# A change to a kernel

A Trainium2 kernel in Tile for eight cores. Each change is traced through the code before it is run; then its result is given, and at the end why.

## The inputs

From the reference program:

~~~python
D_MODEL = 1024
BATCH = 1
SEQ = 256
DEPTH = 1
N_ATTN_HEADS = 8
ATTN_HEAD_DIM = 64
ATTN_WIDTH = N_ATTN_HEADS * ATTN_HEAD_DIM
MOBA_BLOCK = 256
MOBA_TOPK = 3
Q_BLOCK = 128
GMLP_GROUPS = 8
GMLP_GROUP_DIM = 64
GMLP_WIDTH = GMLP_GROUPS * GMLP_GROUP_DIM
GMLP_CHUNK = 128
IN_SPLITS = (ATTN_WIDTH, 2 * ATTN_WIDTH, 3 * ATTN_WIDTH,
             3 * ATTN_WIDTH + GMLP_WIDTH, 3 * ATTN_WIDTH + 2 * GMLP_WIDTH,
             3 * ATTN_WIDTH + 2 * GMLP_WIDTH + D_MODEL)
IN_COLS = 3 * ATTN_WIDTH + 2 * GMLP_WIDTH + 2 * D_MODEL
PEER_HEADS = 8
PEER_N_KEYS = 128
PEER_N_EXPERTS = PEER_N_KEYS * PEER_N_KEYS
PEER_QUERY_DIM = 256
PEER_HALF = PEER_QUERY_DIM // 2
PEER_TOPK = 16
PEER_TOKEN_BLOCK = 128
ALPHA = float((2.0 * DEPTH) ** 0.25)
BETA = float((8.0 * DEPTH) ** -0.25)
LN_EPS = 1e-5
kernel_name = 'moba_gmlp_peer_deepnorm_adaln_block'
_drawn_inputs = setup_float32
def setup_float32(seed: int = 0) -> dict:
    key = jax.random.key(0)
    ks = jax.random.split(key, 24)
    L, D = DEPTH, D_MODEL
    nrm = lambda k, shape, s: jax.random.normal(k, shape, jnp.float32) * s
    return {
        'x': nrm(ks[0], (BATCH, SEQ, D), 1.0),
        'c': nrm(ks[1], (BATCH, D), 1.0),
        'w_cond': nrm(ks[2], (L, D, 6 * D), 0.2 * D ** -0.5),
        'b_cond': nrm(ks[3], (L, 6 * D), 0.01),
        'w_in': nrm(ks[4], (L, D, IN_COLS), D ** -0.5),
        'w_attn_up': nrm(ks[5], (L, ATTN_WIDTH, D), ATTN_WIDTH ** -0.5),
        'w_gmlp_up': nrm(ks[6], (L, GMLP_WIDTH, D), GMLP_WIDTH ** -0.5),
        'w_out': nrm(ks[7], (L, D, D), BETA * D ** -0.5),
        'sgu_ln_g': 1.0 + nrm(ks[8], (L, GMLP_GROUPS, GMLP_GROUP_DIM), 0.02),
        'sgu_ln_b': nrm(ks[9], (L, GMLP_GROUPS, GMLP_GROUP_DIM), 0.02),
        'w_spatial': nrm(ks[10], (L, GMLP_GROUPS, GMLP_CHUNK, GMLP_CHUNK), 0.5 * GMLP_CHUNK ** -0.5),
        'b_spatial': 1.0 + nrm(ks[11], (L, GMLP_GROUPS, GMLP_CHUNK), 0.02),
        'ln1_g': 1.0 + nrm(ks[12], (L, D), 0.02),
        'ln1_b': nrm(ks[13], (L, D), 0.02),
        'w_peer_q': nrm(ks[14], (L, D, PEER_HEADS * PEER_QUERY_DIM), D ** -0.5),
        'peer_sub_keys': nrm(ks[15], (L, PEER_HEADS, 2, PEER_N_KEYS, PEER_HALF), PEER_HALF ** -0.5),
        'peer_u': nrm(ks[16], (L, PEER_N_EXPERTS, D), D ** -0.5),
        'peer_v': nrm(ks[17], (L, PEER_N_EXPERTS, D), BETA),
        'ln2_g': 1.0 + nrm(ks[18], (L, D), 0.02),
        'ln2_b': nrm(ks[19], (L, D), 0.02),
    }
def setup_float32(seed=0):
    import zlib
    import numpy as np
    out = dict(_drawn_inputs(seed))
    spreads = {}
    factors = {'sgu_ln_g': 15.884,
     'sgu_ln_b': 17.181,
     'b_spatial': 3.417,
     'ln2_g': 24.55,
     'ln2_b': 23.992}
    for name, (base, spread) in spreads.items():
        noise = np.random.default_rng([zlib.crc32(name.encode()), seed]).standard_normal(out[name].shape)
        drawn = base * np.exp(spread * noise) if base else spread * noise
        out[name] = __import__('jax').numpy.asarray(drawn.astype(out[name].dtype))
    for name, factor in factors.items():
        out[name] = (out[name] * factor).astype(out[name].dtype)
    return out
def setup_inputs():
    return {k: jnp.asarray(v).astype(jnp.bfloat16) for k, v in setup_float32(0).items()}
~~~

## The kernel

This version passes the check below.

~~~python
import ml_dtypes
import numpy as np
from concourse import mybir, bass
AX = ("core_a", "core_b", "hbm")
RG = [list(range(8))]
BF = mybir.dt.bfloat16
H = mybir.dt.float16
F32 = mybir.dt.float32
I32 = mybir.dt.int32
ALU = mybir.AluOpType
ACT = mybir.ActivationFunctionType
X_AXIS = mybir.AxisListType.X
ALPHA = float(2.0 ** 0.25)
EPS = 1e-5
NC = 60
def input_shard_spec():
    return {
        "c": (None, AX),
        "w_cond": (None, AX, None),
        "w_attn_up": (None, None, AX),
        "w_gmlp_up": (None, None, AX),
        "sgu_ln_g": (None, AX, None),
        "sgu_ln_b": (None, AX, None),
        "w_spatial": (None, AX, None, None),
        "b_spatial": (None, AX, None),
        "w_out": (None, AX, None),
        "w_peer_q": (None, None, AX),
        "peer_sub_keys": (None, AX, None, None, None),
        "peer_u": (None, AX, None),
        "peer_v": (None, AX, None),
    }
def _bias():
    q = np.arange(128)
    bias = np.full((8, 128, 384), -1e30, np.float32)
    for h in range(8):
        sl = 2.0 ** -(h + 1)
        for tile, off, nk in ((0, 0, 128), (1, 128, 256)):
            t = q[:, None] + 128 * tile
            k = np.arange(nk)[None, :]
            bias[h, :, off:off + nk] = np.where(t >= k, -sl * (t - k), -1e30)
    return bias.astype(ml_dtypes.bfloat16)
def _codes():
    code = [b for b in range(16)]
    code += [a * 16 + b for a in (1, 2, 3) for b in range(8)]
    code += [a * 16 + b for a in (4, 5, 6, 7) for b in range(3)]
    code += [a * 16 for a in range(8, 16)]
    assert len(code) == NC
    need = {a * 16 + b for a in range(16) for b in range(16) if (a + 1) * (b + 1) <= 16}
    assert need <= set(code)
    return code
def _consts():
    p = np.arange(128)
    ident = np.eye(128, dtype=np.float32)
    selm = (np.arange(136)[None, :] == 7 + 8 * (p[:, None] % 16)).astype(np.float32)
    qm = np.where(p[:, None] // 8 == p[None, :] // 8, 1.0 / 1024, 0.0).astype(np.float32)
    cd = np.broadcast_to(np.array(_codes(), dtype=np.float32), (128, NC))
    f = np.concatenate([selm, qm, cd], axis=1).astype(ml_dtypes.bfloat16)
    return ident.astype(ml_dtypes.bfloat16), f
def kernel(tc, ins, outs):
    nc = tc.nc
    V, S, G, T, Y = nc.vector, nc.scalar, nc.gpsimd, nc.tensor, nc.sync
    out = outs[0]
    id_np, cf_np = _consts()
    bias_t = nc.inline_tensor(_bias(), name="alibi_bias")
    id_t = nc.inline_tensor(id_np, name="const_id")
    cf_t = nc.inline_tensor(cf_np, name="const_f")
    SYNC = mybir.DependencyInfo(mybir.DependencyClass.Sync, mybir.DependencyReason.DATA)
    def after(inst, other):
        tc.add_manual_dep(inst.ins, other.ins.name, SYNC, reason="issue order of bulk loads")
        return inst
    from contextlib import ExitStack
    with ExitStack() as es:
        P1 = es.enter_context(tc.sbuf_pool(name="persist", bufs=1))
        UR = es.enter_context(tc.sbuf_pool(name="uraw", bufs=7))
        OH = es.enter_context(tc.sbuf_pool(name="oh", bufs=2))
        PSA = es.enter_context(tc.psum_pool(name="psa", bufs=2))
        PSW = es.enter_context(tc.psum_pool(name="psw", bufs=1))
        PSU = es.enter_context(tc.psum_pool(name="psu", bufs=2))
        PSB = es.enter_context(tc.psum_pool(name="psb", bufs=3))
        def sb(name, shape, dt, tag=None):
            return P1.tile(shape, dt, name=name, tag=tag or name)
        def ps(name, shape, dt=F32):
            return PSA.tile(shape, dt, name=name, tag="psa")
        def psu(name, shape, dt=F32):
            return PSU.tile(shape, dt, name=name, tag="psu")
        def psb(name, shape, dt=F32):
            return PSB.tile(shape, dt, name=name, tag="psb")
        modp1 = sb("modp1", [128, 16], F32)
        modp2 = [sb(f"modp2{j}", [128, (8, 24)[j]], F32) for j in range(2)]
        modr1 = sb("modr1", [128, 8, 16], F32)
        modr2 = [sb(f"modr2{j}", [128, 8, (8, 24)[j]], F32) for j in range(2)]
        cat = sb("cat", [128, 256], H)
        catr = sb("catr", [128, 8, 256], H)
        mrg = sb("mrg", [128, 256], H)
        h2 = sb("h2", [128, 8, 32], H)
        h2r = sb("h2r", [128, 8, 8, 32], H)
        info = [sb(f"info{h}", [48, 128], H) for h in range(2)]
        infor = [sb(f"infor{h}", [128, 3, 16], H) for h in range(2)]
        gs = [sb("gs0", [128, 8, 16, 16], H)]
        gr = [sb(f"gr{h}", [128, 8, 16, 16], H) for h in range(2)]
        pp = [sb(f"pp{h}", [128, 1024], H) for h in range(2)]
        pr0 = gr[0][:].rearrange("p s a b -> p (s a b)")[:, 0:1024].rearrange("p (s d) -> p s d", s=8)
        pr1 = [sb(f"pr1{i}", [128, n], H) for i, n in enumerate((512, 384, 128))]
        fin = [sb(f"fin{h}", [128, 128], BF) for h in range(2)]
        finr = [sb(f"finr{h}", [64, 8, 256], BF) for h in range(2)]
        shared = [modr1, catr, h2r] + modr2 + infor + gr + pr1 + finr
        cT = sb("cT", [128, 1], BF)
        S.dma_start(out=cT[:], in_=ins["c"][0].unsqueeze(1))
        x_sb = sb("x_sb", [128, 2, 1024], BF, "xw0")
        xd = ins["x"][0]
        Y.dma_start(out=x_sb[:, 0, :], in_=xd[0:128, :])
        Y.dma_start(out=x_sb[:, 1, :], in_=xd[128:256, :])
        wc = sb("wc", [128, 6144], BF, "big")
        S.dma_start(out=wc[:, 0:2048], in_=ins["w_cond"][0][:, 0:2048])
        identb = sb("identb", [128, 128], BF)
        Y.dma_start(out=identb[:], in_=id_t[:, :])
        vrow = sb("vrow", [16, 128], BF)
        Y.dma_start(out=vrow[:], in_=ins["b_cond"][0][0:2048].rearrange("(a p) -> a p", p=128))
        pid = Y.partition_id()
        wsrc = sb("wsrc", [128, 512], H)
        V.memset(wsrc[:], 0.0)
        onesb = sb("onesb", [1, 64], BF)
        G.memset(onesb[:], 1.0)
        negh = sb("negh", [128, 2], F32)
        G.memset(negh[:], -0.5)
        epst = sb("epst", [128, 1], F32)
        G.memset(epst[:], EPS)
        onesm = sb("onesm", [128, 128], BF)
        G.memset(onesm[:], 1.0 / 1024)
        ones1 = sb("ones1", [128, 128], BF)
        G.memset(ones1[:], 1.0)
        scr = sb("scr", [128, 1], F32)
        idq = sb("idq", [16, 16], BF)
        oneq = sb("oneq", [1, 16], BF)
        def rsqrt(o, v, n):
            V.tensor_scalar(o, v, EPS, None, op0=ALU.add)
            G.tensor_tensor(o, o, negh[:, 0:n], op=ALU.pow)
        cc = es.enter_context(tc.collective(replica_groups=RG, shared_outs=[t[:] for t in shared], sems=24))
        sem = cc.sems
        nx = [0]
        def xchg(dst, src, **kw):
            k = nx[0]
            nx[0] += 1
            inc = cc.remote_dma_broadcast_einops(dst, src, remote_sem=sem[k], **kw)
            cc.wait_inc(sem[k], inc, acquire=[dst])
        es.enter_context(tc.manual_schedule(engines={mybir.EngineType.PE, mybir.EngineType.DVE, mybir.EngineType.Activation, mybir.EngineType.Pool, mybir.EngineType.SP}))
        G.memset(idq[:], 0.25)
        G.affine_select(idq[:], idq[:], pattern=[[-1, 16]], compare_op=ALU.is_ge, fill=0.0, base=0, channel_multiplier=1)
        G.affine_select(idq[:], idq[:], pattern=[[1, 16]], compare_op=ALU.is_ge, fill=0.0, base=0, channel_multiplier=-1)
        G.memset(oneq[:], 0.0)
        G.memset(oneq[:, 8:16], 0.25)
        S.activation(scr[:], epst[:], ACT.Gelu)
        cth = sb("cth", [128, 1], F32)
        S.activation(cth[:], cT[:], ACT.Tanh, scale=0.5)
        cs = sb("cs", [128, 1], H)
        wsp = sb("wsp", [128, 128], BF)
        S.dma_start(out=wsp[:], in_=ins["w_spatial"][0, 0])
        bsp = sb("bsp", [1, 128], BF)
        sgb = sb("sgb", [128, 2, 64], BF)
        S.dma_start(out=bsp[:], in_=ins["b_spatial"][0])
        pwm = PSW.tile([128, 512], F32, name="pwm")
        def warm(n):
            for _ in range(n):
                T.matmul(pwm[:], wsrc[:, 0:128], wsrc[:], start=True, stop=True)
        for _ in range(4):
            T.matmul(pwm[:], wsrc[:, 0:128], x_sb[:, 1, 0:512], start=True, stop=True)
        vt8 = sb("vt8", [128, 48], F32)
        vg = sb("vg", [128, 16], F32)
        win = ins["w_in"][0].rearrange("(k p) c -> p k c", p=128)
        wqk = sb("wqk", [128, 8, 128], BF, "wqkd")
        wgu = sb("wgu", [128, 8, 64], BF)
        wvg = sb("wvg", [128, 8, 128], BF, "wvg_sE")
        wga = sb("wga", [128, 8, 128], BF, "wga_gt2r")
        wgg = sb("wgg", [128, 8, 128], BF, "wgg_x1z")
        Y.dma_start(out=wvg[:, :, 0:64], in_=win[:, :, bass.ds(pid * 64 + 1024, 64)])
        Y.dma_start(out=wvg[:, :, 64:128], in_=win[:, :, bass.ds(pid * 64 + 2048, 64)])
        xn = sb("xn", [128, 2, 1024], H, "xw1")
        st = sb("st", [128, 2, 2, 6], F32)
        mv = sb("mv", [128, 2, 2], F32)
        rs = sb("rs", [128, 2], F32)
        def xstats(i):
            for j in range(2):
                V.bn_stats(st[:, i, j, :], x_sb[:, i, 512 * j:512 * j + 512])
        def xaggr(i):
            V.bn_aggr(mv[:, i, :], st[:, i].rearrange("p a b -> p (a b)"))
            rsqrt(rs[:, i:i + 1], mv[:, i, 1:2], 1)
        def xnorm(i):
            V.tensor_scalar(xn[:, i, :], x_sb[:, i, :], mv[:, i, 0:1], rs[:, i:i + 1], op0=ALU.subtract, op1=ALU.mult)
        identh = sb("identh", [128, 128], H)
        xstats(0)
        V.scalar_tensor_tensor(cs[:], cth[:], 1.0, cT[:], op0=ALU.add, op1=ALU.mult)
        V.bn_aggr(mv[:, 0, :], st[:, 0].rearrange("p a b -> p (a b)"))
        V.bn_stats(st[:, 1, 0, :], x_sb[:, 1, 0:512])
        rsqrt(rs[:, 0:1], mv[:, 0, 1:2], 1)
        V.bn_stats(st[:, 1, 1, :], x_sb[:, 1, 512:1024])
        V.bn_aggr(mv[:, 1, :], st[:, 1].rearrange("p a b -> p (a b)"))
        rsqrt(rs[:, 1:2], mv[:, 1, 1:2], 1)
        S.copy(identh[:], identb[:])
        pm1 = psu("pm1", [128, 16])
        for j in range(16):
            T.matmul(pm1[:, j:j + 1], wc[:, 128 * j:128 * j + 128], cs[:], start=(j == 0), stop=False, skip_group_check=True)
        T.matmul(pm1[:], vrow[:], idq[:], start=False, stop=False, skip_group_check=True)
        pm1_mm = T.matmul(pm1[:], ones1[0:1, :], oneq[:], start=False, stop=True, skip_group_check=True)
        warm(2)
        V.tensor_scalar(modp1[:], pm1[:], 0.5, None, op0=ALU.mult)
        xchg(modr1[:], modp1[:], repeat="R p f -> S p R f")
        xnorm(0)
        xnorm(1)
        Y.dma_start(out=wqk[:, :, 0:64], in_=win[:, :, bass.ds(pid * 64, 64)])
        after(Y.dma_start(out=wqk[:, :, 64:128], in_=win[:, :, bass.ds(pid * 64 + 512, 64)]), pm1_mm)
        bias = sb("bias", [128, 384], BF)
        Y.dma_start(out=wgu[:], in_=win[:, :, bass.ds(pid * 64 + 1536, 64)])
        Y.dma_start(out=bias[:], in_=bias_t[bass.ds(pid, 1), :, :].rearrange("a p f -> p (a f)"))
        Y.dma_start(out=wga[:], in_=win[:, :, bass.ds(pid * 128 + 2560, 128)])
        Y.dma_start(out=sgb[:, 0, :], in_=ins["sgu_ln_g"][0].broadcast_to([128, 64]))
        Y.dma_start(out=sgb[:, 1, :], in_=ins["sgu_ln_b"][0].broadcast_to([128, 64]))
        Y.dma_start(out=wgg[:], in_=win[:, :, bass.ds(pid * 128 + 3584, 128)])
        def load_wc(j):
            return Y.dma_start(out=wc[:, 2048 + 1024 * j:3072 + 1024 * j], in_=ins["w_cond"][0][:, 2048 + 1024 * j:3072 + 1024 * j])
        load_wc(0)
        wup = sb("wup", [128, 8, 128], BF, "wup_s2")
        Y.dma_start(out=wup[0:64], in_=ins["w_attn_up"][0].rearrange("(r p) c -> p r c", p=64))
        Y.dma_start(out=wup[64:128], in_=ins["w_gmlp_up"][0].rearrange("(r p) c -> p r c", p=64))
        xo = sb("xo", [32, 1024], BF)
        Y.dma_start(out=xo[:], in_=xd[bass.ds(pid * 32, 32), :])
        vraw = sb("vraw", [128, 6, 8], BF)
        Y.dma_start(out=vraw[:, 0:4, :], in_=ins["b_cond"][0][2048:6144].rearrange("(m p k) -> p m k", m=4, k=8))
        Y.dma_start(out=vraw[:, 4, :], in_=ins["ln1_g"][0].rearrange("(p k) -> p k", k=8))
        Y.dma_start(out=vraw[:, 5, :], in_=ins["ln1_b"][0].rearrange("(p k) -> p k", k=8))
        wout = sb("wout", [128, 1024], BF, "wv")
        Y.dma_start(out=wout[:], in_=ins["w_out"][0])
        xb = [psb("xt0", [128, 2, 256], H), psb("xt1", [128, 2, 256], H), psu("xt2", [128, 2, 256], H), psu("xt3", [128, 1, 256], H), psb("xt4", [128, 1, 256], H)]
        xt = [xb[k // 2][:, k % 2] for k in range(6)] + [xb[3][:, 0], xb[4][:, 0]]
        for i, ks in ((0, (0, 1, 2, 3, 4)), (1, (0, 1, 2, 3)), (0, (5,)), (1, (4, 5)), (0, (6,)), (1, (6,)), (0, (7,)), (1, (7,))):
            for k in ks:
                T.transpose(xt[k][:, 128 * i:128 * i + 128], xn[:, i, 128 * k:128 * k + 128], identh[:])
        wspm = sb("wspm", [128, 128], BF)
        G.affine_select(wspm[:], wsp[:], pattern=[[-1, 128]], compare_op=ALU.is_ge, fill=0.0, base=0, channel_multiplier=1)
        ms1 = sb("ms1", [128, 16], F32)
        V.tensor_reduce(ms1[:], modr1[:].rearrange("p r c -> p c r"), axis=X_AXIS, op=ALU.add)
        hT = sb("hT", [128, 8, 256], H, "hTgs")
        for k in range(8):
            if k in (0, 1, 4, 5, 6):
                V.tensor_scalar(hT[:, k, :], xt[k], ms1[:, 8 + k:9 + k], ms1[:, k:k + 1], op0=ALU.mult, op1=ALU.add)
            else:
                S.activation(hT[:, k, :], xt[k], ACT.Identity, bias=ms1[:, k:k + 1], scale=ms1[:, 8 + k:9 + k])
        pvg = ps("pvg", [128, 2, 128])
        pqk = ps("pqk", [128, 256])
        KO = (0, 1, 2, 4, 3, 5, 7, 6)
        def mm_vg(n):
            k = KO[n]
            for i in range(2):
                T.matmul(pvg[:, i, :], hT[:, k, 128 * i:128 * i + 128], wvg[:, k, :], start=(n == 0 and i == 0), stop=(n == 7), skip_group_check=True)
        def mm_qk(n):
            k = KO[n]
            T.matmul(pqk[:], wqk[:, k, :], hT[:, k, :], start=(n == 0), stop=(n == 7))
        for n in range(4):
            mm_vg(n)
        for n in range(4, 7):
            mm_qk(n - 4)
            mm_vg(n)
        mm_vg(7)
        for n in range(3, 8):
            mm_qk(n)
        def zmm(po, w, ks=range(8)):
            for k in ks:
                T.matmul(po, w[:, k, :], hT[:, k, :], start=(k == 0), stop=(k == 7))
        pS = [psb(f"pS{i}", [128, 256]) for i in range(2)]
        QT = ((0, 128), (128, 256))
        for i, (o, n) in enumerate(QT):
            T.matmul(pS[i][:, 0:n], identb[:], bias[:, o:o + n], start=True, stop=False)
        pwt = psu("pwt", [128, 128], BF)
        T.transpose(pwt[:], wspm[:], identb[:])
        pgu = psu("pgu", [128, 256])
        zmm(pgu[64:128, :], wgu, range(5))
        gv = sb("gv", [128, 2, 64], F32)
        S.activation(gv[:], pvg[:, :, 64:128], ACT.Gelu)
        S.activation(scr[:], epst[:], ACT.Exp)
        st2 = sb("st2", [128, 2, 6], F32)
        mv2 = sb("mv2", [128, 2, 2], F32)
        rs2 = sb("rs2", [128, 2], F32)
        vv = sb("vv", [128, 2, 64], H)
        vvb = sb("vvb", [128, 2, 64], H)
        qT = sb("qT", [64, 256], H)
        kT = sb("kT", [64, 256], H)
        vsb = sb("vsb", [128, 2, 64], H)
        wspT = sb("wspT", [128, 128], BF)
        V.tensor_scalar(qT[:], pqk[0:64, :], 0.125, None, op0=ALU.mult)
        V.tensor_copy(kT[:], pqk[64:128, :])
        V.tensor_copy(wspT[:], pwt[:])
        for i, (o, n) in enumerate(QT):
            T.matmul(pS[i][:, 0:n], qT[:, 128 * i:128 * i + 128], kT[:, 0:n], start=False, stop=True)
        zmm(pgu[64:128, :], wgu, range(5, 8))
        for i in range(2):
            V.bn_stats(st2[:, i, :], gv[:, i, :])
        for i in range(2):
            V.bn_aggr(mv2[:, i, :], st2[:, i, :])
        pr_ = sb("pr_", [128, 384], F32)
        prb = sb("prb", [128, 384], H)
        mx = sb("mx", [128, 2], F32)
        sm = sb("sm", [128, 2], F32)
        ptp = [psb(f"ptp{i}", [128, n // 128, 128], H) for i, (o, n) in enumerate(QT)]
        ptb = sb("ptb", [128, 3, 128], H)
        for i, (o, n) in enumerate(QT):
            V.tensor_reduce(mx[:, i:i + 1], pS[i][:, 0:n], axis=X_AXIS, op=ALU.max, negate=True)
            S.activation(pr_[:, o:o + n], pS[i][:, 0:n], ACT.Exp, bias=mx[:, i:i + 1], accum_out=sm[:, i:i + 1])
            if i == 0:
                rsqrt(rs2[:], mv2[:, :, 1], 2)
        S.activation(scr[:], epst[:], ACT.Gelu)
        guT = sb("guT", [128, 256], F32)
        S.activation(guT[64:128, :], pgu[64:128, :], ACT.Gelu)
        def soft(i):
            o, n = QT[i]
            V.tensor_scalar(prb[:, o:o + n], pr_[:, o:o + n], sm[:, i:i + 1], None, op0=ALU.mult)
            for b in range(n // 128):
                j = o // 128 + b
                T.transpose(ptp[i][:, b, :], prb[:, 128 * j:128 * j + 128], identh[:])
        def vvn(i):
            V.tensor_scalar(vv[:, i, :], gv[:, i, :], mv2[:, i, 0:1], rs2[:, i:i + 1], op0=ALU.subtract, op1=ALU.mult)
        sg = sb("sg", [128, 2, 256], H)
        pgate = ps("pgate", [128, 256])
        zmm(pgate[:], wga)
        V.tensor_copy(vsb[:], pvg[:, :, 0:64])
        V.reciprocal(sm[:, 0:1], sm[:, 0:1])
        soft(0)
        pgate2 = psb("pgate2", [128, 256])
        zmm(pgate2[:], wgg, range(4))
        V.reciprocal(sm[:, 1:2], sm[:, 1:2])
        vvn(0)
        soft(1)
        V.tensor_copy(ptb[:, 0:1], ptp[0][:])
        vvn(1)
        V.tensor_copy(ptb[:, 1:3], ptp[1][:])
        G.tensor_tensor(vv[:], vv[:], sgb[:, 0:1, :].broadcast_to([128, 2, 64]), op=ALU.mult)
        G.tensor_tensor(vvb[:], vv[:], sgb[:, 1:2, :].broadcast_to([128, 2, 64]), op=ALU.add)
        psv = psu("psv", [128, 256])
        for i in range(2):
            T.matmul(psv[64:128, 128 * i:128 * i + 128], onesb[:], bsp[:], start=(i == 0), stop=False, skip_group_check=True)
        pat = ps("pat", [64, 256])
        T.matmul(pat[:, 0:128], vsb[:, 0, :], ptb[:, 0, :], start=True, stop=True)
        T.matmul(pat[:, 128:256], vsb[:, 0, :], ptb[:, 1, :], start=True, stop=False)
        T.matmul(pat[:, 128:256], vsb[:, 1, :], ptb[:, 2, :], start=False, stop=True)
        for i in range(2):
            T.matmul(psv[64:128, 128 * i:128 * i + 128], vvb[:, i, :], wspT[:], start=False, stop=(i == 1), skip_group_check=True)
        zmm(pgate2[:], wgg, range(4, 8))
        S.copy(cat[0:64, :], pat[:])
        xchg(catr[0:64], cat[0:64, :], repeat="R p f -> S p R f")
        cat_s = V.tensor_tensor(cat[64:128, :], psv[64:128, :], guT[64:128, :], op=ALU.mult)
        xchg(catr[64:128], cat[64:128, :], repeat="R p f -> S p R f")
        urs = {}
        VT = ((0,), (5,), (6,), (7,), (11,), (12, 13), (14, 15))
        vset = sum(VT, ())
        u_gate = [None]
        def u_dma(**kw):
            r = Y.dma_start(**kw)
            if u_gate[0] is not None:
                after(r, u_gate[0])
            return r
        def u_load(il):
            g0 = [g for g in VT if il in g]
            n = len(g0[0]) if g0 else 1
            t = UR.tile([128, 1024], BF, name="ur", tag="ur") if n == 1 else sb("ur2", [128, 1024 * n], BF, {12: "xw1", 14: "xw0"}[il])
            if not g0:
                urs[il] = t[:]
                return Y.dma_start(out=t[:], in_=ins["peer_u"][0][128 * il:128 * il + 128, :])
            for i in range(n):
                urs[il + i] = t[:, 1024 * i:1024 * i + 1024]
            for a in range(4):
                r = u_dma(out=t[32 * a:32 * a + 32].rearrange("p (g d) -> p g d", d=256),
                                in_=ins["peer_u"][0][128 * il:128 * il + 128 * n, 256 * a:256 * a + 256].rearrange("(g j) d -> j g d", j=32))
            return r
        def u_vt(il):
            V.transpose(uT[:, il].rearrange("p k e -> p (k e)").bitcast(F32).rearrange("p (b g j) -> p b g j", b=4, g=4),
                        urs[il].bitcast(F32).rearrange("p (g i b) -> p b g i", g=4, b=4))
        def u_vtg(il):
            o = uT[:, il].rearrange("p k e -> p (k e)").bitcast(F32).rearrange("p (b g j) -> p b g j", b=4, g=4)
            i = urs[il].bitcast(F32).rearrange("p (g i b) -> p b g i", g=4, b=4)
            for b in range(4):
                V.transpose(o[:, b], i[:, b])
                yield
        def u_st(il, k):
            if il not in vset:
                return uT[:, il, k, :]
            return uT[:, il].rearrange("p k e -> p (k e)").rearrange("p (b e two) -> p b e two", b=4, two=2)[:, k // 2, :, k % 2]
        vm = vt8[:, 16:48]
        G.tensor_scalar(vm, vraw[:, 0:4, :].rearrange("p m k -> p (m k)"), 0.125, None, op0=ALU.mult)
        for lo in (0, 16):
            G.tensor_scalar(vm[:, lo:lo + (16 if lo else 8)], vm[:, lo:lo + (16 if lo else 8)], 0.125, None, op0=ALU.add)
        G.tensor_copy(vg[:], vraw[:, 4:6, :].rearrange("p m k -> p (m k)"))
        S.activation(sg[:, 0, :], pgate[:], ACT.Tanh, scale=0.5)
        S.activation(sg[:, 1, :], pgate2[:], ACT.Tanh, scale=0.5)
        mods = sb("mods", [128, 32], F32)
        def mod_send(g):
            lo, hi = ((0, 8), (8, 32))[g]
            pm2 = (psb if g else ps)("pm2", [128, hi - lo])
            for j in range(lo, hi):
                T.matmul(pm2[:, j - lo:j - lo + 1], wc[:, 1024 * (2 + j // 8) + j % 8:1024 * (3 + j // 8):8], cs[:], start=True, stop=True)
            r = V.scalar_tensor_tensor(modp2[g][:], pm2[:], 0.5, vt8[:, 16 + lo:16 + hi], op0=ALU.mult, op1=ALU.add)
            xchg(modr2[g][:], modp2[g][:], repeat="R p f -> S p R f")
            return r
        def mod_recv(g):
            lo, hi = ((0, 8), (8, 32))[g]
            V.tensor_reduce(mods[:, lo:hi], modr2[g][:].rearrange("p r c -> p c r"), axis=X_AXIS, op=ALU.add)
        mod_send(0)
        after(load_wc(1), cat_s)
        load_wc(2)
        load_wc(3)
        u_load(0)
        keys = sb("keys", [128, 2, 128], BF)
        Y.dma_start(out=keys[:], in_=ins["peer_sub_keys"][0, 0].rearrange("c n h -> n c h"))
        def mat(nm, col):
            m = sb(nm, [128, 8, 32], H)
            G.tensor_copy(m[:], col.unsqueeze(2).broadcast_to([128, 8, 32]))
            return m
        g1m = mat("g1m", vg[:, 0:8])
        b1m = mat("b1m", vg[:, 8:16])
        x1z = sb("x1z", [128, 8, 2, 16, 4], H, "wgg_x1z")
        G.memset(x1z[:], 0.0)
        id32 = sb("id32", [128, 64], H)
        G.tensor_tensor(id32[:], identh[:, 0:64], identh[:, 64:128], op=ALU.add)
        G.tensor_tensor(id32[:, 0:32], id32[:, 0:32], id32[:, 32:64], op=ALU.add)
        nmask = sb("nmask", [128, 2, 128], I32)
        G.iota(nmask[:], pattern=[[0, 2], [1, 128]], base=0, channel_multiplier=0)
        aidx = sb("aidx", [128, 16, 16], H)
        G.iota(aidx[:], pattern=[[1, 16], [0, 16]], base=0, channel_multiplier=0, allow_small_or_imprecise_dtypes=True)
        iotax = sb("iotax", [128, 128, 8], H)
        G.iota(iotax[:], pattern=[[1, 128], [0, 8]], base=0, channel_multiplier=0, allow_small_or_imprecise_dtypes=True)
        pxo = psu("pxo", [128, 8, 32], BF)
        for k in range(8):
            T.transpose(pxo[:, k, :], xo[:, k::8], identb[0:32, 0:32])
        xoT = sb("xoT", [128, 8, 32], H)
        S.activation(xoT[:], pxo[:], ACT.Copy, scale=ALPHA)
        S.preload_act_table_set("natural_log_exp_and_others")
        pG = psb("pG", [128, 256])
        pA = psb("pA", [128, 256])
        for r in range(8):
            T.matmul(pA[:], wup[0:64, r, :], catr[0:64, r, :], start=(r == 0), stop=(r == 7))
        for r in range(8):
            T.matmul(pG[:], wup[64:128, r, :], catr[64:128, r, :], start=(r == 0), stop=(r == 7))
        warm(1)
        m1 = sb("m1", [128, 256], H)
        m2 = sb("m2", [128, 256], H)
        V.scalar_tensor_tensor(m1[:], sg[:, 0, :], 1.0, pA[:], op0=ALU.add, op1=ALU.mult)
        mod_recv(0)
        V.scalar_tensor_tensor(m2[:], sg[:, 1, :], 1.0, pG[:], op0=ALU.add, op1=ALU.mult)
        gt1h = sb("gt1h", [128, 8], F32)
        V.tensor_scalar(gt1h[:], mods[:, 0:8], 0.5, None, op0=ALU.mult)
        V.tensor_tensor(mrg[:], m1[:], m2[:], op=ALU.add)
        po = gs[0][:].rearrange("p s a b -> p s (a b)").rearrange("p s (k t) -> p s k t", k=8)
        por = gr[1][:].rearrange("p s a b -> p s (a b)").rearrange("p s (k t) -> p s k t", k=8)
        pops = [(psb, ps, ps, psu, psb, psb, ps, ps)[k]("pop", [128, 256]) for k in range(3)]
        for src in (m1, m2):
            for k in range(2):
                T.matmul(pops[k][:], wout[:, k::8], src[:], start=(src is m1), stop=(src is m2))
            if src is m1:
                T.matmul(pwm[:, 0:256], wsrc[:, 0:128], wsrc[:, 0:256], start=True, stop=True)
        for k in range(8):
            if k > 1:
                if k > 2:
                    pops.append((psb, ps, ps, psu, psb, psb, ps, ps)[k]("pop", [128, 256]))
                T.matmul(pops[k][:], wout[:, k::8], mrg[:], start=True, stop=True)
            o, i = po[:, :, k, :], pops[k][:].rearrange("p (s t) -> p s t", s=8)
            if k % 2 == 0:
                V.tensor_scalar(o, i, gt1h[:, k:k + 1], None, op0=ALU.mult)
            else:
                pops_op = S.activation(o, i, ACT.Copy, scale=gt1h[:, k:k + 1])
            if k % 4 == 3:
                xchg(por[:, :, k - 3:k + 1, :], po[:, :, k - 3:k + 1, :], rearrange="R p S k t -> S p R k t")
        mp_op = mod_send(1)
        after(u_load(1), pops_op)
        u_load(2)
        u_load(3)
        u_load(4)
        wq = sb("wq", [128, 8, 256], BF)
        uT = sb("uT", [128, 16, 8, 128], BF)
        pts = {}
        def u_tr(il):
            pts[il] = psu("upt", [128, 8, 128], BF)
            for k in range(8):
                T.transpose(pts[il][:, k, :], urs[il][:, k::8], identb[:])
        def u_ev(il, E):
            if E == "V":
                V.tensor_copy(uT[:, il], pts[il][:])
            else:
                S.copy(uT[:, il], pts[il][:])
        PO = (slice(0, 4), slice(4, 6), slice(6, 8))
        pO = [psb(f"pO{g}", [128, sl.stop - sl.start, 32]) for g, sl in enumerate(PO)]
        for g, sl in enumerate(PO):
            T.matmul(pO[g][:], identh[:], xoT[:, sl, :], start=True, stop=False)
            for r in range(8):
                T.matmul(pO[g][:], identh[:], por[:, r, sl, :], start=False, stop=(r == 7))
        def bc(v, n=8):
            return v.unsqueeze(2).broadcast_to([128, n, 32])
        def bcm(v):
            return v.unsqueeze(1).broadcast_to([128, 8, 32])
        def ln_T(nm, y, o, g, b, parts, after_mm):
            sq = sb(nm + "_sq", [128, 8, 32], BF)
            pst = ps(nm + "_st", [128, 32])
            pse = ps(nm + "_se", [128, 32])
            for lo, hi in parts(sq):
                for k in range(lo, hi):
                    T.matmul(pst[:], onesm[:], y[:, k, :], start=(k == 0), stop=(k == 7))
                for k in range(lo, hi):
                    T.matmul(pse[:], onesm[:], sq[:, k, :], start=(k == 0), stop=(k == 7))
            after_mm()
            mu2 = sb(nm + "_mu2", [128, 32], F32)
            muh = sb(nm + "_muh", [128, 32], H)
            va = sb(nm + "_va", [128, 32], F32)
            rd = sb(nm + "_rd", [128, 32], H)
            t = sb(nm + "_t", [128, 8, 32], H)
            hv = (slice(0, 4), slice(4, 8))
            S.activation(mu2[:], pst[:], ACT.Square)
            V.tensor_tensor(va[:], pse[:], mu2[:], op=ALU.subtract)
            S.activation(va[:], va[:], ACT.Ln, bias=epst[:])
            S.activation(rd[:], va[:], ACT.Exp, scale=-0.5)
            V.tensor_copy(muh[:], pst[:])
            for s_ in hv:
                V.tensor_tensor(t[:, s_], y[:, s_], bcm(muh[:])[:, s_], op=ALU.subtract)
            for s_ in hv:
                V.tensor_tensor(t[:, s_], t[:, s_], g[:, s_], op=ALU.mult)
            for s_ in hv:
                V.tensor_tensor(t[:, s_], t[:, s_], bcm(rd[:])[:, s_], op=ALU.mult)
            return [V.tensor_tensor(o[:, s_], t[:, s_], b[:, s_], op=ALU.add) for s_ in hv]
        yy = sb("yy", [128, 8, 32], H)
        def y1_parts(sq):
            for g, sl in enumerate(PO):
                (S.copy if g > 1 else V.tensor_copy)(yy[:, sl], pO[g][:])
                S.activation(sq[:, sl], pO[g][:], ACT.Square)
                yield sl.start, sl.stop
        def y2_parts(sq):
            for g in range(2):
                sl = slice(4 * g, 4 * g + 4)
                V.tensor_tensor(sq[:, sl], yy[:, sl], yy[:, sl], op=ALU.mult)
                yield 4 * g, 4 * g + 4
        def mid1():
            u_tr(1)
        sc2m, sh2m = sb("sc2m", [128, 8, 32], H), sb("sh2m", [128, 8, 32], H)
        gt2c = sb("gt2c", [128, 8], H)
        ln_T("l1", yy[:], yy[:], g1m[:], b1m[:], y1_parts, mid1)
        Y.dma_start(out=wq[:], in_=ins["w_peer_q"][0].rearrange("(p k) c -> p k c", k=8))
        u_load(5)
        u_ev(1, "S")
        gt2r = sb("gt2r", [128, 2, 512], H, "wga_gt2r")
        def mid2():
            mod_recv(1)
            G.tensor_copy(gt2c[:], mods[:, 24:32])
            G.tensor_copy(sc2m[:], mods[:, 16:24].unsqueeze(2).broadcast_to([128, 8, 32]))
            G.tensor_copy(sh2m[:], mods[:, 8:16].unsqueeze(2).broadcast_to([128, 8, 32]))
            for c in range(4):
                G.tensor_copy(x1z[32 * c:32 * c + 32, :, :, :, c], yy[32 * c:32 * c + 32].rearrange("p k (h t) -> p k h t", h=2))
            u_tr(2)
            u_tr(3)
            for d in range(2):
                for k in range(8):
                    T.matmul(pgt[d][:, k::8], gt2c[:, k:k + 1].broadcast_to([128, 128]), identh[:, 64 * d:64 * d + 64], start=True, stop=True)
        pgt = [psb(f"pgt{d}", [128, 512]) for d in range(2)]
        h2_op = ln_T("l2", yy[:], h2[:], sc2m[:], sh2m[:], y2_parts, mid2)
        for g in range(2):
            xchg(h2r[:, :, 4 * g:4 * g + 4, :], h2[:, 4 * g:4 * g + 4, :], repeat="R p k t -> S p R k t")
        u_vt(0)
        u_vt(5)
        u_ev(2, "S")
        u_ev(3, "S")
        u_tr(4)
        u_ev(4, "S")
        S.activation(scr[:], epst[:], ACT.Gelu)
        pkt = ps("pkt", [128, 2, 128], BF)
        for c in range(2):
            T.transpose(pkt[:, c, :], keys[:, c, :], identb[:])
        warm(1)
        kyT = sb("kyT", [128, 2, 128], BF)
        V.tensor_copy(kyT[:], pkt[:])
        u_gate[0] = h2_op[1]
        u_load(6)
        u_gate[0] = None
        u_load(7)
        cf = sb("cf", [128, 264 + NC], BF)
        Y.dma_start(out=cf[:], in_=cf_t[:, :])
        for il in (8, 9, 10, 11, 12):
            u_load(il)
        g2b2 = sb("g2b2", [128, 2, 128], BF)
        for j, nm in enumerate(("ln2_g", "ln2_b")):
            Y.dma_start(out=g2b2[:, j, :], in_=ins[nm][0].rearrange("(c d) -> c d", c=8).unsqueeze(0).broadcast_to([16, 8, 128]))
        u_load(14)
        vw = sb("vw", [128, 16, 1024], BF, "wv")
        vq = [(d, q) for d in range(2) for q in range(4)]
        def v_load(n, gate=None):
            for _ in range(n):
                d, q = vq.pop(0)
                x = Y.dma_start(out=vw[:, 4 * q:4 * q + 4, 512 * d:512 * d + 512],
                                in_=ins["peer_v"][0][512 * q:512 * q + 512, 512 * d:512 * d + 512].rearrange("(a p) d -> p a d", p=128))
                if gate is not None:
                    after(x, gate)
                    gate = None
        v_load(1)
        cdi = sb("cdi", [128, 2, NC], I32)
        G.tensor_copy(cdi[:], cf[:, 264:264 + NC].unsqueeze(1).broadcast_to([128, 2, NC]))
        selm = cf[:, 0:136]
        qm = sb("qm", [128, 128], F32)
        G.tensor_copy(qm[:], cf[:, 136:264])
        h2v = h2r[:].rearrange("p r k (h t) -> p k h r t", h=2)
        pqT = [sb(f"pqT{i}", [128, 2, 128], H) for i in range(2)]
        ga = sb("ga", [128, 16, 256], H, "big")
        def aT(il, mid=None):
            pa = psb("pa", [128, 256])
            for k in range(8):
                if k == 4 and mid:
                    mid()
                T.matmul(pa[:], u_st(il, k), h2v[:, k], start=(k == 0), stop=(k == 7))
            S.activation(ga[:, il, :], pa[:], ACT.Gelu)
        sE = sb("sE", [128, 2, 2, 128], F32, "wvg_sE")
        s2 = sb("s2", [128, 2, 2, 128], F32, "wup_s2")
        top = sb("top", [128, 2, 2, 16], F32)
        pq = [ps(f"pq{i}", [128, 2, 128]) for i in range(2)]
        def pqm(i, ks):
            for k in ks:
                for c in range(2):
                    T.matmul(pq[i][:, c, :], wq[:, k, 128 * c:128 * c + 128], h2v[:, k, i], start=(k == 0 and c == 0), stop=(k == 7), skip_group_check=True)
        def scores(i):
            pss = psu("pss", [128, 2, 128])
            for c in range(2):
                T.matmul(pss[:, c, :], pqT[i][:, c, :], kyT[:, c, :], start=True, stop=True)
            V.scalar_tensor_tensor(sE[:, i].rearrange("p a b -> p (a b)").bitcast(I32), pss[:].rearrange("p a b -> p (a b)").bitcast(I32),
                                   -128, nmask[:].rearrange("p a b -> p (a b)"), op0=ALU.bitwise_and, op1=ALU.bitwise_or)
            next(u6)
            for c in range(2):
                V.max(top[:, i, c, 0:8], sE[:, i, c, :])
        u6 = u_vtg(6)
        next(u6)
        next(u6)
        pqm(0, range(4))
        pqm(1, range(2))
        pqm(0, range(4, 8))
        S.copy(pqT[0][:], pq[0][:])
        pqm(1, range(2, 7))
        scores(0)
        pqm(1, range(7, 8))
        S.copy(pqT[1][:], pq[1][:])
        for d in range(2):
            S.copy(gt2r[:, d, :], pgt[d][:])
        def ut(il):
            u_tr(il)
            u_ev(il, "S")
        aT(0, lambda: scores(1))
        pxr = psu("pxr", [128, 256])
        for k in range(8):
            T.matmul(pxr[:, k::8], x1z[:, k].rearrange("p h t c -> p (h t c)"), id32[:, 0:32], start=True, stop=True)
        x1row = sb("x1row", [128, 256], H)
        x1w = S.activation(x1row[:], pxr[:], ACT.Copy, scale=ALPHA)
        x1r = [sb(f"x1r{h}", [128, 128], H) for h in range(2)]
        for h in range(2):
            Y.dma_start(out=x1r[h][:], in_=x1row[64 * h:64 * h + 64, :].rearrange("q (e d) -> q e d", e=2))
        aT(1)
        aT(2)
        aT(3)
        def onehot(h, t8, mid=None):
            oa = OH.tile([128, 128, 8], H, name="oa", tag="oa")
            ob = OH.tile([128, 128, 8], H, name="ob", tag="ob")
            def col(x):
                return infor[h][:, x, 8 * t8:8 * t8 + 8].unsqueeze(1).broadcast_to([128, 128, 8])
            V.tensor_tensor(oa[:], iotax[:], col(0), op=ALU.is_equal)
            if mid:
                mid()
            V.tensor_tensor(ob[:], iotax[:], col(1), op=ALU.is_equal)
            if t8 == 0:
                G.tensor_tensor(oa[:], oa[:], col(2), op=ALU.mult)
            else:
                V.tensor_tensor(oa[:], oa[:], col(2), op=ALU.mult)
            return oa, ob
        IC = [(i, c) for i in range(2) for c in range(2)]
        for i, c in IC:
            V.match_replace(s2[:, i, c, :], top[:, i, c, 0:8], sE[:, i, c, :], -3e38)
        for i, c in IC:
            V.max(top[:, i, c, 8:16], s2[:, i, c, :])
        u7 = u_vtg(7)
        next(u7)
        idi = sb("idi", [128, 2, 2, 16], I32)
        V.tensor_scalar(idi[:], top[:].bitcast(I32), 127, None, op0=ALU.bitwise_and)
        idx = [sb(f"idx{i}", [128, 2, 16, 16], H) for i in range(2)]
        for i in range(2):
            G.tensor_copy(idx[i][:], idi[:, i].unsqueeze(3).broadcast_to([128, 2, 16, 16]))
        cand = sb("cand", [128, 2, NC], F32)
        def pair(o, a0, na, nb):
            V.tensor_tensor(cand[:, :, o:o + na * nb].rearrange("p i (a b) -> p i a b", a=na),
                            top[:, :, 0, a0:a0 + na].unsqueeze(3).broadcast_to([128, 2, na, nb]),
                            top[:, :, 1, 0:nb].unsqueeze(2).broadcast_to([128, 2, na, nb]), op=ALU.add)
        pair(0, 0, 1, 16)
        pair(16, 1, 3, 8)
        pair(40, 4, 4, 3)
        pair(52, 8, 8, 1)
        next(u7)
        candf = cand[:].rearrange("p a b -> p (a b)").bitcast(I32)
        V.scalar_tensor_tensor(candf, candf, -256, cdi[:].rearrange("p a b -> p (a b)"), op0=ALU.bitwise_and, op1=ALU.bitwise_or)
        next(u7)
        best = sb("best", [128, 2, 16], F32)
        c2 = sb("c2", [128, 2, NC], F32)
        for i in range(2):
            V.max(best[:, i, 0:8], cand[:, i, :])
        for i in range(2):
            V.match_replace(c2[:, i], best[:, i, 0:8], cand[:, i, :], -3e38)
        for i in range(2):
            V.max(best[:, i, 8:16], c2[:, i])
        next(u7)
        dx = sb("dx", [128, 2, 16], F32)
        ge = sb("ge", [128, 2, 16], F32)
        zs = sb("zs", [128, 2], F32)
        V.tensor_tensor(dx[:], best[:], best[:, :, 0:1].broadcast_to([128, 2, 16]), op=ALU.subtract)
        S.activation(dx[:], dx[:], ACT.Tanh, scale=-0.5)
        abi = sb("abi", [128, 2, 2, 16], I32)
        V.tensor_scalar(abi[:, :, 1], best[:].bitcast(I32), 15, None, op0=ALU.bitwise_and)
        V.tensor_scalar(abi[:, :, 0], best[:].bitcast(I32), 4, 15, op0=ALU.logical_shift_right, op1=ALU.bitwise_and)
        abb = sb("abb", [128, 2, 2, 16], H)
        V.tensor_copy(abb[:], abi[:])
        inft = sb("inft", [128, 2, 3, 16], H)
        eq = [sb(f"eq{i}", [128, 2, 16, 16], H) for i in range(2)]
        def lookup(i):
            V.tensor_tensor(eq[i][:], abb[:, i].unsqueeze(2).broadcast_to([128, 2, 16, 16]), aidx[:].unsqueeze(1).broadcast_to([128, 2, 16, 16]), op=ALU.is_equal)
            yield
            V.tensor_tensor(eq[i][:], eq[i][:], idx[i][:], op=ALU.mult)
            yield
            V.tensor_tensor(eq[i][:, :, 0:8], eq[i][:, :, 0:8], eq[i][:, :, 8:16], op=ALU.add)
            yield
            V.tensor_tensor(eq[i][:, :, 0:4], eq[i][:, :, 0:4], eq[i][:, :, 4:8], op=ALU.add)
            yield
            V.tensor_tensor(eq[i][:, :, 0:2], eq[i][:, :, 0:2], eq[i][:, :, 2:4], op=ALU.add)
            yield
            V.tensor_tensor(inft[:, i, 0:2], eq[i][:, :, 0], eq[i][:, :, 1], op=ALU.add)
        def weights():
            V.tensor_scalar(ge[:], dx[:], 1.0, None, op0=ALU.add)
            yield
            V.reciprocal(ge[:], ge[:])
            yield
            V.tensor_scalar(ge[:], ge[:], 2.0, -1.0, op0=ALU.mult, op1=ALU.add)
            yield
            V.tensor_reduce(zs[:], ge[:], axis=X_AXIS, op=ALU.add)
            yield
            V.reciprocal(zs[:], zs[:])
            yield
            V.tensor_tensor(inft[:, :, 2, :], ge[:], zs[:].unsqueeze(2).broadcast_to([128, 2, 16]), op=ALU.mult)
        def weave(*gens):
            gens = list(gens)
            while gens:
                for g in list(gens):
                    try:
                        next(g)
                    except StopIteration:
                        gens.remove(g)
        def send_info(i):
            pin = ps("pin", [48, 128], H)
            T.transpose(pin[:], inft[:, i].rearrange("p a b -> p (a b)"), identh[:])
            r = V.tensor_copy(info[i][:], pin[:])
            xchg(infor[i][:], info[i][:], rearrange="R (x k) (S t) -> S (R k) x t", sizes={"x": 3, "k": 16})
            return r
        ut(8)
        aT(4)
        aT(5)
        ut(9)
        ut(10)
        weave(lookup(0), weights())
        info_op = []
        aT(6, lambda: info_op.append(send_info(0)))
        v_load(1, info_op[0])
        weave(lookup(1), u_vtg(11))
        aT(7)
        aT(8)
        o0 = [onehot(0, 0, lambda: info_op.append(send_info(1)))]
        v_load(2, info_op[1])
        aT(9)
        aT(10)
        aT(11)
        gs_op = [None]
        def gmat(h, t8, o, ev="SS"):
            oa, ob = o
            for b in range(2):
                pg = (psu if b else ps)("pg", [128, 4, 128])
                for q in range(4):
                    T.matmul(pg[:, q, :], ob[:, :, 4 * b + q], oa[:, :, 4 * b + q], start=True, stop=True)
                t0 = 8 * t8 + 4 * b
                gs_op[0] = (S.copy if ev[b] == "S" else V.tensor_copy)(gs[h][:, :, :, t0:t0 + 4].rearrange("p s i t -> p (s i) t"), pg[:].rearrange("p t i -> p i t"))
        gav = ga[:].rearrange("p i (h r t) -> p i h r t", h=2, r=8)
        W = [sb(f"W{h}", [128, 16, 8, 16], H, f"xw{h}") for h in range(2)]
        def wmul(h, i4s=range(4)):
            for i4 in i4s:
                V.tensor_tensor(W[h][:, 4 * i4:4 * i4 + 4], gav[:, 4 * i4:4 * i4 + 4, h], gr[h][:, :, 4 * i4:4 * i4 + 4, :].rearrange("p r i t -> p i r t"), op=ALU.mult)
        gs.append(sb("gs1", [128, 8, 16, 16], H, "hTgs"))
        o0.append(onehot(0, 1))
        u_vt(12)
        u_vt(13)
        gmat(0, 1, o0[1])
        gmat(0, 0, o0[0], "VS")
        xchg(gr[0][:], gs[0][:], rearrange="R p S i t -> S p R i t")
        v_load(4, gs_op[0])
        u_vt(14)
        u_vt(15)
        for il in range(12, 15):
            aT(il)
        o1 = [onehot(1, 0)]
        wmul(0, range(3))
        aT(15)
        wmul(0, [3])
        o1.append(onehot(1, 1))
        S.preload_act_table_set("natural_log_exp_and_others")
        def v_mm(h, lo, n, mid=None, at=12):
            pv = psb("pv", [128, n])
            for il in range(16):
                if mid and il == at:
                    mid()
                T.matmul(pv[:], W[h][:, il].rearrange("p r t -> p (r t)"), vw[:, il, lo:lo + n], start=(il == 0), stop=(il == 15))
            return pv
        def v_out(h, lo, n, pv, dst=None):
            V.tensor_tensor(pp[h][:, lo:lo + n], pv[:], gt2r[:].rearrange("p d o -> p (d o)")[:, lo:lo + n], op=ALU.mult)
            if dst is not None:
                xchg(dst[:], pp[h][:, lo:lo + n], rearrange="R (S t) d -> S (R t) d")
        epsr = sb("epsr", [1, 130], F32)
        G.memset(epsr[:], EPS)
        G.memset(epsr[:, 128:129], 0.0)
        G.memset(epsr[:, 129:130], 1.0)
        ov = out[0].flatten().rearrange("(r h q d) -> h q r d", r=8, h=2, q=64)
        class Finish:
            def __init__(self, h):
                self.h = h
                self.mv = sb(f"mv3{h}", [128, 2], F32)
                if h == 0:
                    y = sb("y0", [128, 128], F32)
                    V.tensor_reduce(y[:], pr0.rearrange("q r d -> q d r"), axis=X_AXIS, op=ALU.add)
                    V.tensor_tensor(y[:], y[:], x1r[0][:], op=ALU.add)
                    self.tiles = [y, y]
                    return
                self.tiles = [psu("pf", [128, 128]), psb("pf2", [128, 128])]
                for o in self.tiles:
                    T.matmul(o[:], identh[:], x1r[1][:], start=True, stop=False)
            def sel(self, c, src):
                for o in self.tiles:
                    T.matmul(o[:], selm[:, 7 - c:135 - c], src, start=False, stop=(c == 7))
            def stats(self):
                h = self.h
                junk = sb(f"junk{h}", [128, 128], BF)
                S.activation(junk[:], self.tiles[1][:], ACT.Square, accum_out=self.mv[:, 1:2])
                V.tensor_reduce(self.mv[:, 0:1], self.tiles[0][:], axis=X_AXIS, op=ALU.add)
            def mm(self):
                self.pms = ps("pms", [128, 2])
                T.matmul(self.pms[:], epsr[:, 0:128], epsr[:, 128:130], start=True, stop=False)
                T.matmul(self.pms[:], qm[:], self.mv[:], start=False, stop=True)
            def end(self):
                h, pf, pms = self.h, self.tiles[0], self.pms
                msq = sb(f"msq{h}", [128, 1], F32)
                nv = sb(f"nv{h}", [128, 1], F32)
                mt = sb(f"mt{h}", [128, 2], F32)
                V.tensor_copy(mt[:], pms[:])
                S.activation(msq[:], mt[:, 0:1], ACT.Square)
                S.activation(nv[:], msq[:], ACT.Ln, bias=mt[:, 1:2], scale=-1.0)
                S.activation(nv[:], nv[:], ACT.Exp, scale=-0.5)
                yn = sb(f"yn{h}", [128, 128], F32)
                V.scalar_tensor_tensor(yn[:], pf[:], mt[:, 0:1], g2b2[:, 0, :], op0=ALU.subtract, op1=ALU.mult)
                V.scalar_tensor_tensor(fin[h][:], yn[:], nv[:], g2b2[:, 1, :], op0=ALU.mult, op1=ALU.add)
                for q in self.parts():
                    xchg(finr[h][q].rearrange("q r (e d) -> q r e d", e=2), fin[h][2 * q.start:2 * q.stop], repeat="R (q e) d -> S q R e d", sizes={"e": 2})
            def parts(self):
                return [slice(0, 32), slice(32, 64)] if self.h else [slice(0, 64)]
            def store(self):
                h = self.h
                for q, E in zip(self.parts(), (Y, S)):
                    E.dma_start(out=ov[h][q], in_=finr[h][q])
        def gmat1():
            gmat(1, 0, o1[0])
            gmat(1, 1, o1[1])
            xchg(gr[1][:], gs[1][:], rearrange="R p S i t -> S p R i t")
        v_out(0, 0, 512, v_mm(0, 0, 512, gmat1))
        wmul(1)
        v_out(0, 512, 512, v_mm(0, 512, 512))
        xchg(pr0[:], pp[0][:], rearrange="R (S t) (c d) -> S (t c) R d", sizes={"c": 8})
        f0 = Finish(0)
        f0.stats()
        v_out(1, 0, 512, v_mm(1, 0, 512), pr1[0])
        p = v_mm(1, 512, 384, f0.mm, 8)
        f0.end()
        v_out(1, 512, 384, p, pr1[1])
        p = v_mm(1, 896, 128)
        f1 = Finish(1)
        for c in range(4):
            f1.sel(c, pr1[0][:, 128 * c:128 * c + 128])
        for c in range(3):
            f1.sel(4 + c, pr1[1][:, 128 * c:128 * c + 128])
        v_out(1, 896, 128, p, pr1[2])
        f0.store()
        f1.sel(7, pr1[2][:])
        f1.stats()
        f1.mm()
        f1.end()
        f1.store()
~~~

## The check

Each version is built for the chip and then run in the instruction-level simulator with its race detector on. The run must end, and the outputs must be finite and agree with the reference within bounds. A version can fail by a data race, a semaphore race, a deadlock, NaN or inf, wrong values, a read of memory that it has not written, or a refusal by the build. The simulator fills memory that was never written with NaN and refuses most reads of bytes that still belong to an earlier tile. Tile gives a tile its slot at its first write; tiles of one tag take their slots in the order in which the code first writes them, while other ready work may be reordered; a deadlock over slots is found when the kernel is built. The race detector takes semaphore waits and drains, with what follows from them, as order. Queue order serves between TensorE's matmuls and transposes, except in the row-tile case below; on another engine it does not order a compute instruction's write after an earlier compute instruction's read, whatever the distance. It also counts as data races, when nothing orders them, two engines on one PSUM bank and 32-partition quadrant, reads included; two matmuls from different row tiles of one tiling mode into one bank and quadrant; and two Pool instructions in which different Q7 cores both read or both write the same 16 partitions, the cores being counted from each operand's start partition. A wait on an engine's compute instruction covers its earlier compute instructions. Most reads of SBUF or PSUM bytes last written under another tensor's name are refused, padding included.

## Change 1, to the kernel above

~~~diff
--- before.py
+++ after.py
@@ -348,7 +348,7 @@
         cat_s = V.tensor_tensor(cat[64:128, :], psv[64:128, :], guT[64:128, :], op=ALU.mult)
         xchg(catr[64:128], cat[64:128, :], repeat="R p f -> S p R f")
         urs = {}
-        VT = ((0,), (5,), (6,), (7,), (11,), (12, 13), (14, 15))
+        VT = ((0,), (5,), (6,), (7,), (8, 9), (10, 11), (12, 13), (14, 15))
         vset = sum(VT, ())
         u_gate = [None]
         def u_dma(**kw):
@@ -359,7 +359,7 @@
         def u_load(il):
             g0 = [g for g in VT if il in g]
             n = len(g0[0]) if g0 else 1
-            t = UR.tile([128, 1024], BF, name="ur", tag="ur") if n == 1 else sb("ur2", [128, 1024 * n], BF, {12: "xw1", 14: "xw0"}[il])
+            t = UR.tile([128, 1024], BF, name="ur", tag="ur") if n == 1 else sb("ur2", [128, 1024 * n], BF, {8: "hTgs", 12: "xw1", 14: "xw0"}[il]) if il != 10 else catr[:].rearrange("p r t -> p (r t)").bitcast(BF)
             if not g0:
                 urs[il] = t[:]
                 return Y.dma_start(out=t[:], in_=ins["peer_u"][0][128 * il:128 * il + 128, :])
@@ -576,7 +576,7 @@
         u_load(7)
         cf = sb("cf", [128, 264 + NC], BF)
         Y.dma_start(out=cf[:], in_=cf_t[:, :])
-        for il in (8, 9, 10, 11, 12):
+        for il in (8, 10, 12):
             u_load(il)
         g2b2 = sb("g2b2", [128, 2, 128], BF)
         for j, nm in enumerate(("ln2_g", "ln2_b")):
@@ -592,7 +592,6 @@
                 if gate is not None:
                     after(x, gate)
                     gate = None
-        v_load(1)
         cdi = sb("cdi", [128, 2, NC], I32)
         G.tensor_copy(cdi[:], cf[:, 264:264 + NC].unsqueeze(1).broadcast_to([128, 2, NC]))
         selm = cf[:, 0:136]
@@ -751,23 +750,23 @@
             r = V.tensor_copy(info[i][:], pin[:])
             xchg(infor[i][:], info[i][:], rearrange="R (x k) (S t) -> S (R k) x t", sizes={"x": 3, "k": 16})
             return r
-        ut(8)
         aT(4)
         aT(5)
-        ut(9)
-        ut(10)
-        weave(lookup(0), weights())
+        weave(lookup(0), weights(), u_vtg(8))
         info_op = []
-        aT(6, lambda: info_op.append(send_info(0)))
-        v_load(1, info_op[0])
-        weave(lookup(1), u_vtg(11))
-        aT(7)
+        aT(6)
+        aT(7, lambda: info_op.append(send_info(0)))
+        v_load(3, info_op[0])
+        u_vt(9)
+        u_vt(10)
         aT(8)
-        o0 = [onehot(0, 0, lambda: info_op.append(send_info(1)))]
-        v_load(2, info_op[1])
         aT(9)
         aT(10)
         aT(11)
+        o0 = [onehot(0, 0)]
+        u_vt(11)
+        o0.append(onehot(0, 1))
+        u_vt(12)
         gs_op = [None]
         def gmat(h, t8, o, ev="SS"):
             oa, ob = o
@@ -783,20 +782,19 @@
             for i4 in i4s:
                 V.tensor_tensor(W[h][:, 4 * i4:4 * i4 + 4], gav[:, 4 * i4:4 * i4 + 4, h], gr[h][:, :, 4 * i4:4 * i4 + 4, :].rearrange("p r i t -> p i r t"), op=ALU.mult)
         gs.append(sb("gs1", [128, 8, 16, 16], H, "hTgs"))
-        o0.append(onehot(0, 1))
-        u_vt(12)
-        u_vt(13)
-        gmat(0, 1, o0[1])
-        gmat(0, 0, o0[0], "VS")
+        gmat(0, 0, o0[0])
+        gmat(0, 1, o0[1], "VS")
         xchg(gr[0][:], gs[0][:], rearrange="R p S i t -> S p R i t")
-        v_load(4, gs_op[0])
+        weave(lookup(1), u_vtg(13))
+        aT(12)
+        aT(13, lambda: info_op.append(send_info(1)))
+        v_load(5, info_op[1])
         u_vt(14)
         u_vt(15)
-        for il in range(12, 15):
-            aT(il)
-        o1 = [onehot(1, 0)]
+        aT(14)
         wmul(0, range(3))
         aT(15)
+        o1 = [onehot(1, 0)]
         wmul(0, [3])
         o1.append(onehot(1, 1))
         S.preload_act_table_set("natural_log_exp_and_others")
~~~

### Trace

1. Hunks in order.
- `VT`: 8 to 11 become pairs `(8, 9)`, `(10, 11)`; `vset` gains 8, 9, 10.
- `u_load`: pair 8 takes tag `hTgs`; pair 10 takes a bf16 view of `catr`.
- Load loop: `(8, 10, 12)`.
- The early `v_load(1)` goes.
- Middle section: `ut(8)`, `ut(9)`, `ut(10)` go. `u_vtg(8)` joins the first weave, and `u_vt(9)` to `u_vt(12)` take new places. `send_info(0)` moves to `aT(7)`, and `v_load(3, info_op[0])` follows. Both half-0 onehots come after `aT(11)`.
- Tail: `gmat` order changes, `lookup(1)` is woven with `u_vtg(13)`, `send_info(1)` moves into `aT(13)`, `v_load(5, info_op[1])` follows, and `onehot(1, 0)` comes after `aT(15)`.

2. Tag `hTgs`: do its three tiles fit and follow one another? `hT` is 8·256·2 = 4096 bytes per partition, pair 8 is 2048·2 = 4096, and `gs1` is 8·16·16·2 = 4096. First writes come in the order `hT`, pair 8 (DMA), `gs1` (in `gmat(1, ...)`). The last reads of `hT` are in `zmm(pgate2[:], wgg, range(4, 8))`, far ahead of the load. The last read of pair 8 is `u_vt(9)`, ahead of `gmat1`. No instruction on this chain waits on a later one.

3. `catr` as a load buffer: 8·256 = 2048 fp16 elements, so the bf16 view is [128, 2048]. For a = 0, the destination `t[0:32]` becomes 32 x 8 x 256. The source is rows 1280 to 1535, columns 0 to 255, arranged as j = 32, g = 8, d = 256. The shapes match, and a = 3 takes columns 768 to 1023. Could a peer still write `catr`? Both exchanges into it are awaited with `acquire=[dst]`, and the `pA` and `pG` matmuls, which are its only readers, come after those waits. The DMA writes under the same tensor, so the dependency on those matmuls is tracked, and the remote writes precede them. Nothing sends into `catr` later. `urs[10]` and `urs[11]` are the columns 0:1024 and 1024:2048.

4. UR slots: the single loads are now 0 to 7, eight tiles over 7 slots. Only `u_load(7)` reuses a slot, that of tile 1, whose last reader `u_tr(1)` is issued before `u_load(7)` and does not depend on it. This is looser than the earlier twelve tiles.

5. `v_load`: `vq` holds 2·4 = 8 pieces, and 3 + 5 = 8, so `pop(0)` never meets an empty list. `info_op[0]` is appended inside `aT(7, ...)` before `v_load(3, info_op[0])`; `info_op[1]` is appended inside `aT(13, ...)` before `v_load(5, info_op[1])`. With the early `v_load(1)` gone, the first write of `vw` is the gated one; `wout`, the previous tile of tag `wv`, was last read by the `pops` matmuls. The first `v_mm` comes after all eight pieces.

6. Who writes `uT[:, il]` before each `aT(il)`? `aT` reads `u_st(il, k)`, which for every il in `vset` is a view of `uT[:, il]`.
- il = 4: `u_tr(4)`, `u_ev(4, "S")`, earlier.
- il = 5: `u_vt(5)`; il = 6 and 7: the generators `u6` and `u7`. `u6` is stepped twice at first and once in each `scores`, four blocks in all. `u7` is stepped four times before `best` is finished.
- il = 8: `weave(lookup(0), weights(), u_vtg(8))`, run to exhaustion before `aT(8)`.
- il = 9 and 10: `u_vt(9)`, `u_vt(10)`, before `aT(8)`.
- il = 11: the lines read `aT(8)`, `aT(9)`, `aT(10)`, `aT(11)`, then `o0 = [onehot(0, 0)]`, then `u_vt(11)`. The write comes after the read.

7. Is there any other writer of `uT[:, 11]`? `weave(lookup(1), u_vtg(11))` is removed by the diff. The `u_tr`/`u_ev` path is used for 1, 2, 3 and 4 only, now that the three `ut` calls are gone. So `aT(11)` issues 8 matmuls whose stationary operand is `uT[:, 11]` with no writer before them in program order.

8. Could the tool move `u_vt(11)` ahead? Dependencies come from access order as traced: the later transpose is a write after that read, so it is made to wait for the matmuls. `manual_schedule` also lists PE and DVE. The order is therefore fixed the wrong way round.

9. What lies in those bytes? `uT` is `sb("uT", [128, 16, 8, 128], BF)` under its own tag in the one-buffer pool; no other tile names that tag. Slice 11 is bytes 22528 to 24575 of the tile in each partition, never written. The matmul reads the memory fill, NaN, and `S.activation(ga[:, 11, :], pa[:], ACT.Gelu)` would carry it on to `W` and the output. First met is the unwritten read.

10. Remaining slices: `u_vt(12)` precedes `aT(12)`, `u_vtg(13)` is exhausted before `aT(13)`, and `u_vt(14)` and `u_vt(15)` precede `aT(14)`. `W[1]` (tag `xw1`) and `W[0]` (`xw0`) are first written after those transposes have read the pair buffers.

11. OH slots: two `oa` and two `ob` are taken for half 0, and both `gmat(0, ...)` calls read them before `onehot(1, 0)`. `lookup(1)` precedes `send_info(1)`, and the weave with `weights()` had already filled `inft[:, :, 2, :]` for both halves. `infor[1]` is exchanged in `aT(13)`, before `onehot(1, 0)`.

12. Weighing: buffers, tags, slots and the load counts close. The certain fault, present on every schedule, is `aT(11)` ahead of `u_vt(11)`: a read of memory nothing has written. NaN downstream is its consequence, so the forecast is the unwritten read, with NaN as the other face of the same fault.

Verdict before the run: it reads memory that it has not written, or goes out of bounds (chance of passing: 3 in 100).

### Result

The version read memory that it had not written, or went out of bounds.

~~~text
concourse.bass_interp.WorkerFailure: Worker process crashed during simulation: 1 (exit code 1), 2 (exit code 1), 3 (exit code 1), 4 (exit code 1), 5 (exit code 1), 6 (exit code 1), 7 (exit code 1), 8 (exit code 1)
Worker 1 raised RuntimeError: Attempt to read data for sbuf tensor uT_578 (id: 108) accessed memory that's uninitialized
(The other workers' errors are in this exception's `raised`, and on stderr.)
~~~

## Trying a fix

Step 6 of the trace found this, and steps 7 to 9 confirm it. The read of `uT_578` refused as uninitialized is consistent with `aT(11)` reading `uT[:, 11]` before `u_vt(11)`. A repair must write the slice first; every other slice is written before its `aT`.

~~~diff
--- before.py
+++ after.py
@@ -763,7 +763,7 @@
         aT(9)
         aT(10)
+        u_vt(11)
         aT(11)
         o0 = [onehot(0, 0)]
-        u_vt(11)
         o0.append(onehot(0, 1))
         u_vt(12)
~~~

`u_vt(11)` needs only the pair load into `catr`, whose first half `u_vt(10)` already uses, so the matmuls of `aT(11)` find a written slice and no wait closes a cycle. The count of transposes stays the same and no buffer is added. The remaining risk is a hidden fault after this point, in the `hTgs` handover, the later exchanges or the `vw` loads; steps 2, 5 and 11 hold, so that risk is small. Chance of passing: 90 in 100.

The patched version passed the check.

The pass confirms that slice 11 lacked its producer and settles the forecast's doubts about `hTgs`, the later exchanges and `vw` in the simulator; the patched version was not run on a chip. The patch cures the fault. It gives up only the place of the transpose between the half-0 onehots, so `onehot(0, 0)` now follows it on the Vector engine. Adding `u_vtg(11)` to the first weave would also write the slice before `aT(11)`, by the code (not run).

## Why change 1 failed

The rule is the check's own: a matmul's read of memory that was never written is refused. Tile takes its dependencies from the order of the code, so a transpose traced after the matmuls that read its slice becomes a write after a read instead of their producer.

Before change 1, `weave(lookup(1), u_vtg(11))` protected slice 11.

A chip would be harmed, by the code (not run): the matmuls would take whatever bytes lay in that slice, so `ga[:, 11, :]` would be wrong.

The trace in hindsight. Step 7 and the il = 11 entry of step 6 decided it, and they hold. Step 9's bytes recount right: 11·2048 = 22528, to 24575.

One slip, in step 6: "stepped four times before `best` is finished". Three `next(u7)` calls come before that, and the fourth follows `V.max(best[:, i, 8:16], c2[:, i])`. It is still ahead of `aT(7)`, so nothing hangs on it.

The patched version keeps the `catr` view, the `hTgs` pair, the 3 + 5 loads and the gates, so its pass settles those doubts in the simulator. The trace names no second fault; the NaN of steps 9 and 12 is a consequence that the refusal forestalled.

To carry over. When a change moves or replaces the producers of a sliced buffer in an unrolled sequence, list for each slice its writer and its first reader, and check that the writer comes earlier in the code.
